# A change to a kernel

A Trainium2 kernel in Tile for eight cores. Each change is traced through the code before it is run; then its result is given, and at the end why.

## The inputs

From the reference program:

~~~python
D_MODEL = 1024
BATCH = 1
SEQ = 2048
DEPTH = 1
CHUNK = 64
N_META = 16
D_CONV = D_MODEL // 2
N_SB_HEADS = 8
SB_HEAD_DIM = 64
D_SB = N_SB_HEADS * SB_HEAD_DIM
D_MIX = D_CONV + D_SB
CONV_WIDTH = 31
Q_BLOCK = 128
D_IN_PROJ = 3 * D_CONV + 4 * D_SB
RMS_EPS = 1e-6
LN_EPS = 1e-5
kernel_name = "hymba_conformer_stickbreaking_trunk"
_drawn_inputs = setup_float32
def setup_float32(seed: int = 0) -> dict:
    key = jax.random.key(0)
    ks = jax.random.split(key, 12)
    f32 = jnp.float32
    nrm = lambda k, shape, s: jax.random.normal(k, shape, f32) * s
    return {
        "x": nrm(ks[0], (BATCH, SEQ, D_MODEL), 1.0),
        "meta_tokens": nrm(ks[1], (N_META, D_MODEL), 1.0),
        "pre_norm_g": 1.0 + nrm(ks[2], (DEPTH, D_MODEL), 0.02),
        "post_norm_g": 1.0 + nrm(ks[3], (DEPTH, D_MODEL), 0.02),
        "w_in": nrm(ks[4], (DEPTH, D_MODEL, D_IN_PROJ), D_MODEL ** -0.5),
        "conv_w": nrm(ks[5], (DEPTH, CONV_WIDTH, D_CONV), CONV_WIDTH ** -0.5),
        "conv_b": nrm(ks[6], (DEPTH, D_CONV), 0.02),
        "conv_ln_g": 1.0 + nrm(ks[7], (DEPTH, D_CONV), 0.02),
        "conv_ln_b": nrm(ks[8], (DEPTH, D_CONV), 0.02),
        "w_pw2": nrm(ks[9], (DEPTH, D_CONV, D_CONV), D_CONV ** -0.5),
        "b_pw2": nrm(ks[10], (DEPTH, D_CONV), 0.02),
        "w_out": nrm(ks[11], (DEPTH, D_MIX, D_MODEL), D_MIX ** -0.5),
    }
def setup_float32(seed=0):
    import zlib
    import numpy as np
    out = dict(_drawn_inputs(seed))
    spreads = {}
    factors = {'post_norm_g': 4.248,
     'conv_b': 3.023,
     'conv_ln_g': 4.783,
     'conv_ln_b': 5.923,
     'b_pw2': 3.341}
    for name, (base, spread) in spreads.items():
        noise = np.random.default_rng([zlib.crc32(name.encode()), seed]).standard_normal(out[name].shape)
        drawn = base * np.exp(spread * noise) if base else spread * noise
        out[name] = __import__('jax').numpy.asarray(drawn.astype(out[name].dtype))
    for name, factor in factors.items():
        out[name] = (out[name] * factor).astype(out[name].dtype)
    return out
def setup_inputs():
    return {k: jnp.asarray(v).astype(jnp.bfloat16) for k, v in setup_float32(0).items()}
~~~

## The kernel

This version passes the check below.

~~~python
import ml_dtypes
import numpy as np
import concourse.bass as bass
from concourse import mybir
DT = mybir.dt
ALU = mybir.AluOpType
AF = mybir.ActivationFunctionType
BF = DT.bfloat16
F32 = DT.float32
GROUPS = [list(range(8))]
NB = 16
A_BLKS = 8
B1 = 4
B2 = 3
KPAD = 128
def input_shard_spec():
    return {}
def _bf(a):
    return np.asarray(a, dtype=np.float32).astype(ml_dtypes.bfloat16)
def _consts():
    ident = np.eye(128, dtype=np.float32)
    q = np.arange(128)[:, None]
    k = np.arange(128)[None, :]
    neg = np.where(k < q, 0.0, -30000.0).astype(np.float32)
    m32 = (np.arange(128)[:, None] % 32 == np.arange(32)[None, :]).astype(np.float32)
    ones = np.full((128, 128), 1.0 / 512.0, np.float32)
    cst = np.concatenate([ident, neg, m32, ones], axis=1)
    sel = np.zeros((8, 76, 76), np.float32)
    for r in range(8):
        sel[r] = np.eye(76)
        if r == 0:
            sel[r, 0:30, 0:30] = 0
            for j in range(16):
                sel[r, 60 + j, 14 + j] = 1.0
    return _bf(cst), _bf(sel.reshape(8 * 76, 76))
def kernel(tc, ins, outs):
    nc = tc.nc
    out = outs[0]
    out2 = out[0]
    x = ins["x"][0]
    w_in = ins["w_in"][0]
    cst_np, sel_np = _consts()
    cst_d = nc.inline_tensor(cst_np, name="cst_tab")
    sel_d = nc.inline_tensor(sel_np, name="sel_tab")
    pid = nc.sync.partition_id()
    pidv = nc.vector.partition_id()
    pida = nc.scalar.partition_id()
    from contextlib import ExitStack
    es = ExitStack()
    P1 = es.enter_context(tc.tile_pool(name="const", bufs=1))
    W3 = es.enter_context(tc.tile_pool(name="work", bufs=3))
    W2 = es.enter_context(tc.tile_pool(name="work2", bufs=2))
    PZ = es.enter_context(tc.tile_pool(name="pz", bufs=2, space=bass.MemoryType.PSUM))
    PT = es.enter_context(tc.tile_pool(name="pt", bufs=2, space=bass.MemoryType.PSUM))
    PM = es.enter_context(tc.tile_pool(name="pm", bufs=3, space=bass.MemoryType.PSUM))
    PO = es.enter_context(tc.tile_pool(name="po", bufs=1, space=bass.MemoryType.PSUM))
    ET = mybir.EngineType
    es.enter_context(tc.manual_schedule(engines={ET.PE, ET.Activation, ET.DVE}))
    es.enter_context(nc.allow_non_contiguous_dma(reason="small strided loads"))
    def t1(shape, dt, name, tag=None):
        return P1.tile(shape, dt, name=name, tag=tag or name)
    def after(d, first):
        tc.add_manual_dep(d.ins, first.ins.name, mybir.DependencyInfo(mybir.DependencyClass.Sync, mybir.DependencyReason.DATA), reason="dma order")
    umT = t1([128, 8, 128], BF, "umT")
    nc.gpsimd.memset(umT[:], 0.0)
    warm = t1([1, 8], F32, "warm")
    nc.vector.memset(warm[:], 0.0)
    nc.scalar.activation(out=warm[:], in_=warm[:], func=AF.Sigmoid)
    xo = t1([128, 2, 1024], BF, "xo")
    hm = t1([76, 1024], BF, "hm", "T3")
    xv = x.rearrange("(b r p) d -> p r b d", b=2, r=8, p=128)
    nc.sync.dma_start(out=xo[:, 0, :], in_=xv[:, bass.ds(pid, 1), 0, :].rearrange("p r d -> p (r d)"))
    nc.sync.dma_start(out=xo[:, 1, :], in_=xv[:, bass.ds(pid, 1), 1, :].rearrange("p r d -> p (r d)"))
    nc.sync.dma_start(out=hm[0:30, :], in_=x[bass.ds((pid * 128 + 2018) % 2048, 30), :])
    nc.sync.dma_start(out=hm[30:60, :], in_=x[bass.ds(pid * 128 + 994, 30), :])
    cst = t1([128, 416], BF, "cst")
    nc.scalar.dma_start(out=cst[:], in_=cst_d[:, :])
    ident = cst[:, 0:128]
    negm = cst[:, 128:256]
    m32 = cst[:, 256:288]
    ones = cst[:, 288:416]
    vrow = t1([24, 128], BF, "vrow")
    nc.scalar.dma_start(out=vrow[0:8, :], in_=ins["pre_norm_g"][0].rearrange("(a p) -> a p", p=128))
    nc.gpsimd.dma_start(out=hm[60:76, :], in_=ins["meta_tokens"][:, :])
    for j, nm in enumerate(("conv_b", "conv_ln_g", "conv_ln_b", "b_pw2")):
        nc.gpsimd.dma_start(out=vrow[8 + 4 * j:12 + 4 * j, :], in_=ins[nm][0].rearrange("(a p) -> a p", p=128))
    wnat = t1([31, 512], BF, "wnat")
    nc.gpsimd.dma_start(out=wnat[:], in_=ins["conv_w"][0])
    wglu = t1([128, 8, 1536], BF, "wglu", "G")
    wv_ = w_in.rearrange("(k p) n -> p k n", p=128)
    wqkvg = t1([128, 8, 256], BF, "wqkvg")
    for j in range(4):
        q, i = (nc.sync, pid) if j < 2 else (nc.scalar, pida)
        q.dma_start(out=wqkvg[:, :, 64 * j:64 * j + 64], in_=wv_[:, :, bass.ds(i * 64 + 1536 + 512 * j, 64)])
    sel = t1([76, 76], BF, "sel")
    nc.sync.dma_start(out=sel[:], in_=sel_d[bass.ds(pid * 76, 76), :])
    nc.sync.dma_start(out=wglu[:, :, 512:768], in_=wv_[:, :, 512:768])
    wpw2 = t1([128, 4, 512], BF, "wpw2")
    pgb = t1([128, 1024], BF, "pgb")
    pgb2 = t1([128, 512], BF, "pgb2")
    xrB = t1([128, 2, 512], BF, "xrB")
    xrC = t1([128, 1024], BF, "xrC")
    def late_loads(first):
        after(nc.sync.dma_start(out=wpw2[:], in_=ins["w_pw2"][0].rearrange("(k p) n -> p k n", p=128)), first)
        after(nc.sync.dma_start(out=pgb[:], in_=ins["post_norm_g"][0:1, :].to_broadcast([128, 1024])), first)
        for h in range(2):
            after(nc.sync.dma_start(out=pgb2[64 * h:64 * h + 64, :], in_=ins["post_norm_g"][0:1, 512 * h:512 * h + 512].to_broadcast([64, 512])), first)
        for b in range(NB - A_BLKS):
            for h in range(2):
                p, c = 64 * h + 16 * (b % 4), b // 4
                after(nc.sync.dma_start(out=xrB[p:p + 16, c, :], in_=x[bass.ds(pid * 16 + 128 * (A_BLKS + b), 16), 512 * h:512 * h + 512]), first)
        after(nc.sync.dma_start(out=xrC[:], in_=x[128 * 15:2048, :]), first)
    vec = t1([128, 24], F32, "vec")
    g8 = t1([128, 8], F32, "g8")
    convb, lng, lnb, bpw = (vec[:, 8 + 4 * j:12 + 4 * j] for j in range(4))
    vps = PM.tile([128, 8], BF, name="vps", tag="m")
    nc.tensor.transpose(vps[:, :], vrow[0:8, :], ident[0:8, 0:8])
    nc.scalar.activation(out=g8[:], in_=vps[:], func=AF.Copy, scale=32.0)
    mhalf = t1([128, 4], F32, "mhalf")
    nc.gpsimd.memset(mhalf[:], -0.5)
    ss = t1([128, 5], F32, "ss")
    rs = t1([128, 3], F32, "rs")
    un = t1([128, 2, 1024], BF, "un", "T1")
    junkh = t1([128, 1024], BF, "junkh", "T5")
    def rstd(c, m, s2=None):
        a2 = 1024e-6 if s2 is None else ss[0:m, s2:s2 + 1]
        nc.vector.tensor_scalar(out=rs[0:m, c:c + 1], in0=ss[0:m, c:c + 1], scalar1=a2, scalar2=None if s2 is None else 1024e-6, op0=ALU.add, **({} if s2 is None else {"op1": ALU.add}))
        return nc.gpsimd.tensor_tensor(out=rs[0:m, c:c + 1], in0=rs[0:m, c:c + 1], in1=mhalf[0:m, 0:1], op=ALU.pow)
    uh = t1([76, 1024], BF, "uh", "T4")
    for b in range(2):
        nc.scalar.activation(out=un[:, b, 0:512], in_=xo[:, b, 0:512], func=AF.Square, accum_out=ss[:, b:b + 1])
        nc.vector.scalar_tensor_tensor(out=un[:, b, 512:1024], in0=xo[:, b, 512:1024], scalar=1.0, in1=xo[:, b, 512:1024], op0=ALU.mult, op1=ALU.mult, accum_out=ss[:, 3 + b:4 + b])
        rstd(b, 128, 3 + b)
    nc.scalar.activation(out=junkh[0:76, :], in_=hm[:], func=AF.Square, accum_out=ss[0:76, 2:3])
    nc.vector.tensor_scalar(out=un[:, 0, :], in0=xo[:, 0, :], scalar1=rs[:, 0:1], scalar2=None, op0=ALU.mult)
    nc.vector.tensor_scalar(out=un[:, 1, :], in0=xo[:, 1, :], scalar1=rs[:, 1:2], scalar2=None, op0=ALU.mult)
    rs_done = rstd(2, 76)
    def late_pool(inst):
        after(inst, rs_done)
    uT = t1([128, 2, 8, 128], BF, "uT")
    uall = [t1([128, 8, 1024], BF, f"uall{b}") for b in range(2)]
    uT_done, uT_act = {}, {}
    def norm_t(b):
        pt = PT.tile([128, 8, 128], BF, name="pt", tag="pt")
        pt2 = PM.tile([128, 8, 128], BF, name="pt2", tag="m")
        for k in range(8):
            nc.tensor.transpose((pt if k < 5 else pt2)[:, k, :], un[:, b, 128 * k:128 * k + 128], ident)
        uT_done[b] = nc.vector.tensor_tensor(out=uT[:, b, 0:5, :], in0=pt[:, 0:5, :], in1=g8[:, 0:5].unsqueeze(2).to_broadcast([128, 5, 128]), op=ALU.mult)
        for k in range(5, 8):
            uT_act[b] = nc.scalar.activation(out=uT[:, b, k, :], in_=pt2[:, k, :], func=AF.Copy, scale=g8[:, k:k + 1])
    def gather_u(b):
        with tc.collective(replica_groups=GROUPS, shared_outs=[uall[b][:]], sems=1, stream=f"u{b}") as cc:
            inc = cc.remote_dma_broadcast_einops(uall[b][:], uT[:, b, :, :].rearrange("p k t -> p (k t)"), remote_sem=cc.sems[0], repeat="R p f -> S p R f")
            cc.wait_inc(cc.sems[0], inc, acquire=[uall[b][:]])
    def load_glu(lo, hi, *firsts):
        d = nc.sync.dma_start(out=wglu[:, :, lo:hi], in_=wv_[:, :, lo:hi])
        for f in firsts:
            after(d, f)
        return d
    norm_t(0)
    gather_u(0)
    nc.vector.tensor_scalar(out=uh[:], in0=hm[:], scalar1=rs[0:76, 2:3], scalar2=None, op0=ALU.mult)
    norm_t(1)
    load_b = load_glu(768, 1024, uT_done[0], uT_act[0])
    load_glu(0, 512, uT_done[0], uT_act[0])
    mark = nc.gpsimd.memset(uall[1][0:1, 0, 0:8], 0.0)
    after(mark, load_b)
    gather_u(1)
    uav = [uall[b][:].rearrange("p r (k t) -> p r k t", k=8) for b in range(2)]
    def pe_warm(n):
        wm = PZ.tile([128, 512], F32, name="wm", tag="z")
        for _ in range(n):
            nc.tensor.matmul(wm[:, 0:256], ident, cst[:, 0:256], start=True, stop=True)
    pe_warm(6)
    ph = PM.tile([128, 8, 60], F32, name="ph", tag="m")
    pm = PM.tile([128, 8, 16], F32, name="pm", tag="m")
    for k in range(8):
        nc.tensor.matmul(ph[:, k, :], uh[:, 128 * k:128 * k + 128], sel[:, 0:60], start=True, stop=True)
        nc.tensor.matmul(pm[:, k, :], uh[:, 128 * k:128 * k + 128], sel[:, 60:76], start=True, stop=True)
    uhT = t1([128, 8, 60], BF, "uhT")
    nc.vector.tensor_tensor(out=uhT[:], in0=ph[:], in1=g8[:].unsqueeze(2).to_broadcast([128, 8, 60]), op=ALU.mult)
    nc.vector.tensor_tensor(out=umT[:, :, 112:128], in0=pm[:], in1=g8[:].unsqueeze(2).to_broadcast([128, 8, 16]), op=ALU.mult)
    xs = t1([128, 4, 2, 160], BF, "xs")
    late_pool(nc.gpsimd.memset(xs[:, :, :, 158:160], 0.0))
    sgb = t1([128, 4, 2, 158], BF, "sgb")
    X = t1([128, 4, 1280], BF, "X", "X")
    def glu_mm(half, cb):
        pg = PM.tile([128, 2, 158], F32, name="pg", tag="m")
        ws = [wglu[:, k, half + 128 * cb: half + 128 * cb + 128] for k in range(8)]
        for k in range(8):
            nc.tensor.matmul(pg[:, :, 30:158], ws[k], uT[:, :, k, :], start=(k == 0), stop=False, skip_group_check=True)
            if k == 4:
                yield pg
        for k in range(8):
            nc.tensor.matmul(pg[:, :, 0:30], ws[k], uhT[:, k, :].rearrange("p (s t) -> p s t", s=2), start=False, stop=(k == 7), skip_group_check=True)
    def glu_b():
        for cb in range(4):
            for pg in glu_mm(512, cb):
                pass
            nc.scalar.activation(out=sgb[:, cb, :, :], in_=pg[:], func=AF.Sigmoid)
            yield
    def glu_a():
        pg = None
        for cb in range(5):
            if cb:
                last = nc.vector.tensor_tensor(out=xs[:, cb - 1, :, 0:158], in0=pg[:], in1=sgb[:, cb - 1, :, :], op=ALU.mult)
            if cb < 4:
                for pg in glu_mm(0, cb):
                    yield
                yield
        xf = xs[:].rearrange("p c s t -> p (c s t)")
        for r in range(4):
            for g in range(4):
                q = nc.gpsimd if g == 0 or (g == 1 and r < 2) else nc.sync
                q.dma_start(out=X[32 * r:32 * r + 32, g, 0:1276], in_=xf[32 * g:32 * g + 32, r:r + 1276])
        late_loads(last)
        yield
    GB = glu_b()
    next(GB)
    wrep = t1([31, 16, 4, 32], BF, "wrep", "T2")
    late_pool(nc.gpsimd.tensor_copy(wrep[:], wnat[:].rearrange("p (g c) -> p g c", c=32).unsqueeze(2).to_broadcast([31, 16, 4, 32])))
    wps = PM.tile([128, 16, 32], F32, name="wps", tag="m")
    for g in range(16):
        nc.tensor.matmul(wps[:, g, :], wrep[:, g, :, :].rearrange("p f c -> p (f c)"), ident[0:31, 0:32], start=True, stop=True)
    wsel = t1([128, 16, 8], BF, "wsel")
    for r in range(4):
        nc.vector.tensor_copy(wsel[32 * r:32 * r + 32, :, :], wps[32 * r:32 * r + 32, :, :].rearrange("p g (d f) -> p g d f", f=4)[:, :, :, r])
    WD = t1([128, 128, 32], BF, "WD", "WD")
    for c in range(4):
        nc.gpsimd.tensor_tensor(out=WD[:, 32 * c:32 * c + 32, :], in0=wsel[:].rearrange("p g d -> p (g d)")[:, 32 * c:32 * c + 32].unsqueeze(2).to_broadcast([128, 32, 32]),
                                in1=m32.unsqueeze(1).to_broadcast([128, 32, 32]), op=ALU.mult)
    vps2 = PM.tile([128, 24], BF, name="vps2", tag="m")
    nc.tensor.transpose(vps2[:, :], vrow[:], ident[0:24, 0:24])
    nc.scalar.copy(vec[:, 8:24], vps2[:, 8:24])
    qk = t1([128, 2048], BF, "qk")
    kT = t1([128, KPAD + 2048], BF, "kT")
    after(nc.gpsimd.memset(kT[64:128, :], 0.0), uT_done[1])
    vv = t1([128, 17, 64], BF, "vv")
    gs = t1([128, 16, 64], BF, "gs")
    next(GB)
    pkm = PM.tile([128, 16], F32, name="pkm", tag="m")
    for k in range(8):
        nc.tensor.matmul(pkm[0:64, :], wqkvg[:, k, 64:128], umT[:, k, 112:128], start=(k == 0), stop=(k == 7))
    nc.vector.tensor_copy(kT[0:64, 112:128], pkm[0:64, :])
    pvm = PM.tile([128, 64], F32, name="pvm", tag="m")
    for k in range(8):
        nc.tensor.matmul(pvm[:], umT[:, k, :], wqkvg[:, k, 128:192], start=(k == 0), stop=(k == 7))
    nc.vector.tensor_copy(vv[:, 0, :], pvm[:])
    proj_done = {}
    def proj(j):
        b, r0 = j // 2, 4 * (j % 2)
        pq = PM.tile([128, 512], F32, name="pq", tag="m")
        for k in range(8):
            nc.tensor.matmul(pq[:], wqkvg[:, k, 0:128], uav[b][:, r0:r0 + 4, k, :], start=(k == 0), stop=(k == 7))
            if k % 2 == 1:
                yield
        nc.scalar.copy(kT[0:64, KPAD + 512 * j:KPAD + 512 * j + 512], pq[64:128, :])
        proj_done[j] = nc.scalar.copy(qk[:, 512 * j:512 * j + 512], pq[:])
        pv = PM.tile([128, 4, 128], F32, name="pv", tag="m")
        for i in range(4):
            for k in range(8):
                nc.tensor.matmul(pv[:, i, :], uav[b][:, r0 + i, k, :], wqkvg[:, k, 128:256], start=(k == 0), stop=(k == 7))
            yield
        nc.scalar.copy(vv[:, 1 + 4 * j:5 + 4 * j, :], pv[:, :, 0:64])
        sg = W2.tile([128, 4, 64], F32, name="sg")
        nc.scalar.activation(out=sg[:], in_=pv[:, :, 64:128], func=AF.Sigmoid)
        nc.vector.tensor_tensor(out=gs[:, 4 * j:4 * j + 4, :], in0=pv[:, :, 64:128], in1=sg[:], op=ALU.mult)
        yield
    NA = 3
    abufs = []
    for i in range(NA):
        ab = t1([128, KPAD + 2048], BF, f"ab{i}")
        late_pool(nc.gpsimd.memset(ab[:, 0:112], 0.0))
        abufs.append(ab)
    PB = [t1([128, 2072], F32, f"PB{i}") for i in range(2)]
    for pb_ in PB:
        late_pool(nc.gpsimd.memset(pb_[:, 2064:2065], 1.0))
    sA = t1([64, 8, 128], BF, "sA")
    sB1 = t1([64, 8, B1 * 16], BF, "sB1")
    sB2 = t1([64, 8, 64], BF, "sB2")
    late_pool(nc.gpsimd.memset(sB2[:], 0.0))
    fold = t1([128, 2, 64], F32, "fold")
    for h in range(2):
        late_pool(nc.gpsimd.tensor_tensor(out=fold[:, h, :], in0=ident[:, 0:64], in1=ident[:, 64:128], op=ALU.add))
    sC = t1([16, 4, 128], BF, "sC")
    rA = t1([128, 4, 128], BF, "rA")
    rB1 = t1([128, 4, B1 * 16], BF, "rB1")
    rB2 = t1([128, 4, 64], BF, "rB2")
    rC = t1([128, 4, 128], BF, "rC")
    def chunks(i):
        n = i + 1
        res = []
        while n > 0:
            if n > 4:
                c = 4
            elif n == 4:
                c = 2
            else:
                c = n
            res.append(c)
            n -= c
        return res
    class Chunk:
        pass
    seq = []
    for i in range(NB):
        hi = KPAD + 128 * (i + 1)
        cl = chunks(i)
        done = 0
        for ci, n in enumerate(cl):
            c = Chunk()
            c.i, c.first, c.last, c.hi = i, ci == 0, ci == len(cl) - 1, hi
            c.lo_b = hi - 128 * n
            c.lo = c.lo_b - 16 if c.last else c.lo_b
            c.w = c.hi - c.lo
            c.base = KPAD + 128 * (i + 1) - 2064
            c.b0 = c.lo_b // 128 - (1 if c.last else 0)
            c.nb = n + (1 if c.last else 0)
            c.j0, done = done, done + c.nb
            seq.append(c)
            hi = c.lo_b
    ob = PO.tile([128, 512], F32, name="ob")
    oblk = [ob[:, 64 * i:64 * i + 64] for i in range(2)]
    def st_z(c):
        z = PZ.tile([128, 512], F32, name="z", tag="z")
        nc.tensor.matmul(z[:, 0:c.w], qk[:, 128 * c.i:128 * c.i + 128], kT[:, c.lo:c.hi], start=True, stop=not c.first, skip_group_check=True)
        if c.first:
            nc.tensor.matmul(z[:, c.w - 128:c.w], ident, negm, start=False, stop=True, skip_group_check=True)
        c.s = W3.tile([128, 512], F32, name="s")
        nc.scalar.activation(out=c.s[:, 0:c.w], in_=z[:, 0:c.w], func=AF.Sigmoid, scale=-0.125)
    def st_scan(c):
        ab, Pb = abufs[c.i % NA], PB[c.i % 2]
        a0, a1 = c.lo - c.base, c.hi - c.base
        s = c.s
        nc.vector.tensor_tensor_scan(out=Pb[:, a0:a1][:, ::-1], data0=s[:, 0:c.w][:, ::-1], data1=s[:, 0:c.w][:, ::-1],
                                     initial=(1.0 if c.first else Pb[:, a1:a1 + 1]), op0=ALU.mult, op1=ALU.bypass)
        (nc.vector if c is seq[-1] else nc.gpsimd).tensor_tensor(out=ab[:, c.lo:c.hi], in0=Pb[:, a0 + 1:a1 + 1], in1=Pb[:, a0:a1], op=ALU.subtract)
    sb_done = {}
    def st_T(c, dn):
        ab = abufs[c.i % NA] if c else None
        pt = PT.tile([128, 8, 128], BF, name="pt", tag="pt")
        if c:
            for j in range(c.nb):
                nc.tensor.transpose(pt[:, j, :], ab[:, 128 * (c.b0 + j):128 * (c.b0 + j) + 128], ident)
        if dn:
            i = dn.i
            if i < 15:
                ps = pt[0:64, 7, :]
                pe_last = nc.tensor.transpose(ps, dn.so[:], ident)
            else:
                ps = pt[0:16, 4:8, :]
                for q in range(4):
                    pe_last = nc.tensor.transpose(ps[:, q, :], dn.so[:, 16 * q:16 * q + 16], ident)
        if c:
            c.aT = W3.tile([128, 5, 128], BF, name="aT")
            ev = nc.scalar.copy(c.aT[:, 0:c.nb, :], pt[:, 0:c.nb, :])
            if dn:
                after(ev, pe_last)
        if dn:
            if i < A_BLKS:
                nc.scalar.copy(sA[:, i, :], ps)
            elif i < 15:
                b, sB = (i - A_BLKS, sB1) if i < A_BLKS + B1 else (i - A_BLKS - B1, sB2)
                sb_done[i] = nc.scalar.copy(sB[:, :, 16 * b:16 * b + 16], ps.rearrange("d (s t) -> d s t", t=16))
            else:
                nc.scalar.copy(sC[:], ps)
    so_done = {}
    def st_av(c):
        o = oblk[c.i % 2]
        for j in range(c.nb):
            mm = nc.tensor.matmul(o, c.aT[:, j, :], vv[:, c.b0 + j, :], start=(c.j0 + j == 0), stop=(c.last and j == c.nb - 1), skip_group_check=True)
            if c.j0 + j == 0 and c.i:
                after(mm, so_done[c.i - 1])
    def st_so(c):
        i = c.i
        c.so = W2.tile([128, 64], BF, name="so")
        so_done[i] = nc.vector.tensor_tensor(out=c.so[:], in0=oblk[i % 2], in1=gs[:, i, :], op=ALU.mult)
    sent = {}
    def exch(dst, src, stream, rearrange=None, repeat=None, sizes=None, first=None):
        with tc.collective(replica_groups=GROUPS, shared_outs=[dst], sems=1, stream=stream) as cc:
            (recv,) = cc.sems
            inc = cc.remote_dma_broadcast_einops(dst, src, remote_sem=recv, rearrange=rearrange, repeat=repeat, sizes=sizes)
            sent[stream] = cc.last_trigger
            if first is not None:
                tc.add_manual_dep(cc.last_trigger.ins, first.ins.name, mybir.DependencyInfo(mybir.DependencyClass.NoSync, mybir.DependencyReason.DATA), reason="send order")
            cc.wait_inc(recv, inc, acquire=[dst])
    cT = t1([128, 2, 4, 128], BF, "cT")
    call = t1([128, 8, 512], BF, "call", "WD")
    def conv_path():
        yy = t1([128, 4, 2, 256], BF, "yy", "T1")
        pc = None
        for cb in range(5):
            if cb:
                nc.scalar.activation(out=yy[:, cb - 1, 0, :], in_=pc[:].rearrange("p s t -> p (s t)"), func=AF.Identity, bias=convb[:, cb - 1:cb])
                nc.scalar.activation(out=yy[:, cb - 1, 1, :], in_=pc[:].rearrange("p s t -> p (s t)"), func=AF.Square, bias=convb[:, cb - 1:cb])
            if cb == 4:
                break
            pc = PM.tile([128, 2, 128], F32, name="pc", tag="m")
            for d in range(8):
                for g in range(4):
                    nc.tensor.matmul(pc[32 * g:32 * g + 32, :, :], WD[:, (cb * 4 + g) * 8 + d, :],
                                     X[:, g, 320 * cb:320 * cb + 320].rearrange("p (s t) -> p s t", s=2)[:, :, 4 * d:4 * d + 128], start=(d == 0), stop=(d == 7),
                                     tile_position=(0, 32 * g), skip_group_check=True)
                if d % 4 == 3:
                    yield
        yield
        pst = PM.tile([128, 2, 256], F32, name="pst", tag="m")
        for cb in range(4):
            nc.tensor.matmul(pst[:].rearrange("p a t -> p (a t)"), ones, yy[:, cb, :, :].rearrange("p a t -> p (a t)"), start=(cb == 0), stop=(cb == 3))
        yield
        mu2 = t1([128, 2, 256], F32, "mu2")
        mub = t1([128, 256], BF, "mub")
        nc.scalar.activation(out=mu2[:, 0, :], in_=pst[:, 0, :], func=AF.Square)
        mu_done = nc.scalar.copy(mub[:], pst[:, 0, :])
        after(nc.vector.tensor_tensor(out=mu2[:, 1, :], in0=pst[:, 1, :], in1=mu2[:, 0, :], op=ALU.subtract), mu_done)
        yield
        vd = t1([128, 2], F32, "vd")
        vj = t1([128, 128], BF, "vj")
        for sg_ in range(2):
            nc.vector.scalar_tensor_tensor(out=vj[:], in0=mu2[:, 1, 128 * sg_:128 * sg_ + 128], scalar=0.0, in1=ident, op0=ALU.max, op1=ALU.mult, accum_out=vd[:, sg_:sg_ + 1])
        vr = t1([128, 2], F32, "vr")
        nc.vector.tensor_scalar(out=vr[:], in0=vd[:], scalar1=1e-5, scalar2=None, op0=ALU.add)
        nc.gpsimd.tensor_tensor(out=vr[:], in0=vr[:], in1=mhalf[:, 0:2], op=ALU.pow)
        yn = t1([128, 4, 256], BF, "yn", "T2")
        yn2 = t1([128, 4, 256], BF, "yn2", "T3")
        sl = t1([128, 4, 256], BF, "sl", "T4")
        lin = t1([128, 4, 256], BF, "lin", "T5")
        cs = t1([128, 4, 256], BF, "cs")
        dd = t1([128, 2, 128], BF, "dd")
        rb = t1([128, 256], BF, "rb")
        nc.vector.tensor_tensor(out=yn[:], in0=yy[:, :, 0, :], in1=mub[:].unsqueeze(1).to_broadcast([128, 4, 256]), op=ALU.subtract)
        yield
        for sg_ in range(2):
            nc.vector.tensor_scalar(out=dd[:, sg_, :], in0=ident, scalar1=vr[:, sg_:sg_ + 1], scalar2=512.0, op0=ALU.mult, op1=ALU.mult)
        yield
        prl = PM.tile([128, 256], F32, name="prl", tag="m")
        nc.tensor.matmul(prl[:], ones, dd[:].rearrange("p s t -> p (s t)"), start=True, stop=True)
        nc.scalar.copy(rb[:], prl[:])
        yield
        nc.vector.tensor_tensor(out=yn2[:], in0=yn[:], in1=rb[:].unsqueeze(1).to_broadcast([128, 4, 256]), op=ALU.mult)
        yield
        for h in range(3):
            if h:
                nc.vector.tensor_tensor(out=cs[:, 2 * h - 2:2 * h, :], in0=lin[:, 2 * h - 2:2 * h, :], in1=sl[:, 2 * h - 2:2 * h, :], op=ALU.mult)
            if h < 2:
                for cb in (2 * h, 2 * h + 1):
                    nc.scalar.activation(out=sl[:, cb, :], in_=yn2[:, cb, :], func=AF.Sigmoid, scale=lng[:, cb:cb + 1], bias=lnb[:, cb:cb + 1])
                    nc.vector.tensor_scalar(out=lin[:, cb, :], in0=yn2[:, cb, :], scalar1=lng[:, cb:cb + 1], scalar2=lnb[:, cb:cb + 1], op0=ALU.mult, op1=ALU.add)
            yield
        pp = None
        for co in range(5):
            if co:
                nc.vector.scalar_tensor_tensor(out=cT[:, :, co - 1, :], in0=pp[:], scalar=bpw[:, co - 1:co], in1=gate[:, co - 1, :, :], op0=ALU.add, op1=ALU.mult)
            if co == 4:
                break
            pp = PM.tile([128, 2, 128], F32, name="pp", tag="m")
            for k in range(4):
                nc.tensor.matmul(pp[:], wpw2[:, k, 128 * co:128 * co + 128], cs[:, k, :], start=(k == 0), stop=(k == 3))
            yield
        exch(call[:], cT[:, 1, :, :].rearrange("p c t -> p (c t)"), "c", repeat="R p f -> S p R f")
        yield
    gate = t1([128, 4, 2, 128], BF, "gate")
    def gate_path():
        pg = None
        for cb in range(5):
            if cb:
                sg = W2.tile([128, 2, 128], F32, name="sgt")
                nc.scalar.activation(out=sg[:], in_=pg[:], func=AF.Sigmoid)
                nc.vector.tensor_tensor(out=gate[:, cb - 1, :, :], in0=pg[:], in1=sg[:], op=ALU.mult)
            if cb == 4:
                break
            pg = PM.tile([128, 2, 128], F32, name="pgt", tag="m")
            for k in range(8):
                nc.tensor.matmul(pg[:], wglu[:, k, 1024 + 128 * cb:1024 + 128 * cb + 128], uT[:, :, k, :], start=(k == 0), stop=(k == 7))
                if k % 4 == 3:
                    yield
        nc.sync.dma_start(out=woc, in_=ins["w_out"][0, 0:512, :].rearrange("(k p) n -> p k n", p=128))
        wosv = ins["w_out"][0, 512:1024, :].rearrange("(h q l) n -> h l q n", h=8, q=4, l=16)
        for h in range(8):
            nc.sync.dma_start(out=wos[16 * h:16 * h + 16, :, :], in_=wosv[h])
        yield
    def outproj(cl, rs_, xres, y, res, tail):
        pz = [PM.tile([128, 512], F32, name="po", tag="m") for _ in range(2)]
        for k in range(4):
            for h in range(2):
                nc.tensor.matmul(pz[h][:], cl(k), woc[:, k, 512 * h:512 * h + 512], start=(k == 0), stop=False)
                if tail or h:
                    yield
        sq = W2.tile([128, 2], F32, name="sq")
        tt = W2.tile([128, 1024], BF, name="tt")
        r = W2.tile([128, 1], F32, name="rr")
        def square(h):
            return nc.scalar.activation(out=tt[:, 512 * h:512 * h + 512], in_=pz[h][:], func=AF.Square, scale=1.0 / 32, accum_out=sq[:, h:h + 1])
        def scaled(h):
            return nc.vector.tensor_tensor(out=tg[:, 512 * h:512 * h + 512], in0=pz[h][:], in1=pgb[:, 512 * h:512 * h + 512], op=ALU.mult)
        if tail:
            tg = t1([128, 1024], BF, "tg", "T1")
        for h in range(2):
            for k in range(4):
                nc.tensor.matmul(pz[h][:], rs_[:, k, :], wos[:, k, 512 * h:512 * h + 512], start=False, stop=(k == 3))
                if k % 2 and not tail:
                    yield
            done = square(h)
            if tail and h == 0:
                after(scaled(0), done)
        yield
        nc.vector.tensor_scalar(out=r[:], in0=sq[:, 0:1], scalar1=sq[:, 1:2], scalar2=1e-6, op0=ALU.add, op1=ALU.add)
        nc.gpsimd.tensor_tensor(out=r[:], in0=r[:], in1=mhalf[:, 0:1], op=ALU.pow)
        yield
        if tail:
            scaled(1)
            nc.scalar.activation(out=tt[:, 512:1024], in_=tg[:, 512:1024], func=AF.Copy, scale=r[:, 0:1])
            nc.vector.scalar_tensor_tensor(out=tt[:, 0:512], in0=tg[:, 0:512], scalar=r[:, 0:1], in1=xres[:, 0:512], op0=ALU.mult, op1=ALU.add)
            res(tt, 0)
            nc.vector.tensor_tensor(out=tt[:, 512:1024], in0=tt[:, 512:1024], in1=xres[:, 512:1024], op=ALU.add)
            res(tt, 1)
        else:
            for h in range(2):
                nc.scalar.activation(out=tt[:, 512 * h:512 * h + 512], in_=pz[h][:], func=AF.Copy, scale=r[:, 0:1])
            yield
            nc.vector.tensor_tensor(out=tt[:, 0:512], in0=tt[:, 0:512], in1=pgb[:, 0:512], op=ALU.mult)
            for h in range(2):
                c = slice(512 * h, 512 * h + 512)
                if h:
                    yield
                    nc.vector.tensor_tensor(out=tt[:, c], in0=tt[:, c], in1=pgb[:, c], op=ALU.mult)
                nc.vector.tensor_tensor(out=y[:, c], in0=tt[:, c], in1=xres[:, c], op=ALU.add)
        yield
    def outproj_b(cl, rs_, xres, y, tail):
        pz = PM.tile([128, 512], F32, name="po", tag="m")
        for k in range(4):
            for h in range(2):
                nc.tensor.matmul(pz[64 * h:64 * h + 64, :], cl(k), woc[:, k, 512 * h:512 * h + 512], start=(k == 0), stop=False, tile_position=(0, 64 * h), skip_group_check=True)
            if k % 2 == 1:
                yield
        for k in range(4):
            for h in range(2):
                nc.tensor.matmul(pz[64 * h:64 * h + 64, :], rs_[:, k, :], wos[:, k, 512 * h:512 * h + 512], start=False, stop=(k == 3), tile_position=(0, 64 * h), skip_group_check=True)
            if k % 2 == 1:
                yield
        sq = W2.tile([128, 2], F32, name="sq")
        tt = W2.tile([128, 512], BF, name="tt")
        r = W2.tile([128, 1], F32, name="rr")
        nc.scalar.activation(out=tt[:], in_=pz[:], func=AF.Square, scale=1.0 / 32, accum_out=sq[:, 0:1])
        yield
        pf = (PZ if tail else PM).tile([128, 512], F32, name="pf", tag="z" if tail else "m")[:, 0:1]
        nc.tensor.matmul(pf, fold[:].rearrange("p h t -> p (h t)"), sq[:, 0:1], start=True, stop=True)
        nc.vector.tensor_scalar(out=r[:], in0=pf, scalar1=1e-6, scalar2=None, op0=ALU.add)
        nc.gpsimd.tensor_tensor(out=r[:], in0=r[:], in1=mhalf[:, 0:1], op=ALU.pow)
        yield
        if tail:
            nc.vector.tensor_tensor(out=tt[:], in0=pz[:], in1=pgb2[:], op=ALU.mult)
            nc.vector.scalar_tensor_tensor(out=y[:], in0=tt[:], scalar=r[:, 0:1], in1=xres, op0=ALU.mult, op1=ALU.add)
        else:
            nc.scalar.activation(out=tt[:], in_=pz[:], func=AF.Copy, scale=r[:, 0:1])
            yield
            nc.vector.tensor_tensor(out=tt[:], in0=tt[:], in1=pgb2[:], op=ALU.mult)
            nc.vector.tensor_tensor(out=y[:], in0=tt[:], in1=xres, op=ALU.add)
        yield
    yA = t1([128, 1024], BF, "yA")
    yB1 = t1([128, 512], BF, "yB1", "T3")
    yB2 = t1([128, 512], BF, "yB2", "T5")
    yAall_ = t1([128, 8, 1024], BF, "yAall_", "uall0")
    yBall_ = t1([128, B1 + B2, 1024], BF, "yBall_", "uall1")
    yAall = yAall_[:]
    yB1all, yB2all = yBall_[:, 0:B1, :], yBall_[:, B1:B1 + B2, :]
    cB = t1([128, 4, 8, 16], BF, "cB")
    callv = call[:].rearrange("p r (c t) -> p r c t", c=4)
    wo = t1([128, 8, 1024], BF, "wo", "G")
    woc, wos = wo[:, 0:4, :], wo[:, 4:8, :]
    def drain(g):
        for _ in g:
            pass
    def copy_c():
        nc.vector.tensor_copy(cB[:], callv[:, :, :, bass.ds(pidv * 16, 16)].rearrange("p b c t -> p c b t"))
        yield
    def send_a():
        exch(rA[:], sA[:].rearrange("d s t -> d (s t)"), "s", rearrange="R (q l) (S f) -> S (R l) q f", sizes={"q": 4, "l": 16})
        yield
    def send_b(r, sb):
        exch(r[:], sb[:].rearrange("d s t -> d (s t)"), "s", rearrange="R (q l) (S f) -> S (R l) q f", sizes={"q": 4, "l": 16})
        yield
    def send_c():
        exch(rC[:].rearrange("p q t -> p (q t)"), sC[:].rearrange("l q t -> l (q t)"), "s", repeat="R l f -> S (R l) f")
        yield
    def halves(t):
        return [t[:, :, 512 * h:512 * h + 512] for h in range(2)]
    def send_y(name, yall, parts, rows, repeat, sizes=None, joint=False, behind=None):
        rows = rows.rearrange("(b p) d -> p b d", p=128)
        if joint:
            with tc.collective(replica_groups=GROUPS, shared_outs=[yall], sems=1, stream=f"{name}0") as cc:
                inc = sum(cc.remote_dma_broadcast_einops(d, s_, remote_sem=cc.sems[0], repeat=repeat, sizes=sizes) for d, s_ in zip(halves(yall), parts))
                cc.wait_inc(cc.sems[0], inc, acquire=[yall])
            yield
            for h in range(2):
                st = nc.sync.dma_start(out=halves(rows)[h], in_=halves(yall)[h])
                if h:
                    after(st, sb_done[A_BLKS + B1 + B2 - 1])
            yield
            return
        for h in range(2):
            exch(halves(yall)[h], parts[h], f"{name}{h}", repeat=repeat, sizes=sizes, first=sent.get(behind))
            if h == 0:
                yield
        for h in range(2):
            nc.sync.dma_start(out=halves(rows)[h], in_=halves(yall)[h])
        yield
    def send_yb(yall, y, b0, n, **kw):
        return send_y(f"yb{b0}_", yall, [y[64 * h:64 * h + 16 * n, :] for h in range(2)], out2[128 * b0:128 * (b0 + n), :], "R (b t) f -> S (R t) b f", {"b": n, "t": 16}, **kw)
    def store_c(y, h):
        nc.scalar.dma_start(out=out2[1920:2048, 512 * h:512 * h + 512], in_=y[:, 512 * h:512 * h + 512])
    P = [proj(j) for j in range(4)]
    GA, GT, CV = glu_a(), gate_path(), conv_path()
    OA = outproj(lambda k: cT[:, 0, k, :], rA[:], xo[:, 0, :], yA, None, False)
    OB1 = outproj_b(lambda k: cB[:, k, 0:4, :].rearrange("p b t -> p (b t)"), rB1[:], xrB[:, 0, :], yB1, False)
    OB2 = outproj_b(lambda k: cB[:, k, 4:8, :].rearrange("p b t -> p (b t)"), rB2[:], xrB[:, 1, :], yB2, True)
    OC = outproj(lambda k: callv[:, 7, k, :], rC[:], xrC[:], None, store_c, True)
    CC, SA, SB1, SB2, SC, SYA = copy_c(), send_a(), send_b(rB1, sB1), send_b(rB2, sB2), send_c(), send_y("ya", yAall, [yA[:, 512 * h:512 * h + 512] for h in range(2)], out2[0:1024, :], "R p f -> S p R f", behind="s")
    SYB1, SYB2 = send_yb(yB1all, yB1, A_BLKS, B1, joint=True), send_yb(yB2all, yB2, A_BLKS + B1, B2, behind="s")
    plan = {}
    def at(g, *ticks):
        for t in ticks:
            plan.setdefault(t, []).append(g)
    early = {}
    def pre(g, *ticks):
        for t in ticks:
            early.setdefault(t, []).append(g)
    at(GB, 0, 0, 0)
    at(GA, 0, 0, 0, 0, 1, 1, 1, 1, 2)
    at(P[1], 1, 2, 2, 2, 3, 3, 3, 4, 4)
    at(P[2], 4, 4, 5, 5, 5, 6, 6, 6, 7)
    at(CV, 7, 7, 7, 8, 8, 8, 9, 9, 9)
    at(CV, *range(10, 19))
    at(GT, 10, 11, 11, 12, 12, 13, 13, 14, 14)
    at(P[3], 15, 15, 16, 16, 17, 17, 18, 18, 19)
    at(SA, 18)
    at(CV, 19, 20, 21, 22, 23)
    at(OA, 22, 23, 24, 24, 25, 25, 26, 26, 27)
    pre(OA, 28, 30, 31, 32)
    at(CC, 27)
    at(SB1, 31)
    at(SYA, 31, 32)
    at(OB1, 29, 30, 34, 35, 35)
    pre(OB1, 37, 38, 39)
    at(SYB1, 39, 43)
    at(OB2, 38, 39)
    at(SB2, 43)
    at(OC, 43, 43, 44)
    at(OB2, 46, 47, 47)
    at(SC, 48)
    at(OB2, 48)
    at(OC, 48, 48, 48, 48, 48)
    at(OB2, 49)
    at(SYB2, 50, 50)
    at(OC, 51, 52, 53, 54)
    LAG = 3
    pe_warm(8)
    drain(P[0])
    load_glu(1024, 1536, proj_done[0])
    nch = len(seq)
    for t in range(nch + LAG + 3):
        cur, told, vold, dn = (seq[t - d] if 0 <= t - d < nch else None for d in (0, LAG, LAG + 1, LAG + 2))
        dn = dn if dn and dn.last else None
        if cur:
            st_z(cur)
        if vold and t <= nch:
            st_av(vold)
        if told or dn:
            st_T(told, dn)
        if vold and t > nch:
            st_av(vold)
        if vold and vold.last:
            st_so(vold)
        for g in early.pop(t, ()):
            next(g, None)
        if cur:
            st_scan(cur)
        for g in plan.pop(t, ()):
            next(g, None)
    for t in sorted({*plan, *early}):
        for g in early.get(t, []) + plan.get(t, []):
            next(g, None)
    for g in [*P, GB, GA, GT, CV, CC, OA, OB1, OB2, OC, SA, SB1, SB2, SC, SYA, SYB1, SYB2]:
        assert next(g, None) is None
    es.close()
~~~

## The check

Each version is built for the chip and then run in the instruction-level simulator with its race detector on. The run must end, and the outputs must be finite and agree with the reference within bounds. A version can fail by a data race, a semaphore race, a deadlock, NaN or inf, wrong values, a read of memory that it has not written, or a refusal by the build. The simulator fills memory that was never written with NaN and refuses most reads of bytes that still belong to an earlier tile. Tile gives a tile its slot at its first write; tiles of one tag take their slots in the order in which the code first writes them, while other ready work may be reordered; a deadlock over slots is found when the kernel is built. The race detector takes semaphore waits and drains, with what follows from them, as order. Queue order serves between TensorE's matmuls and transposes, except in the row-tile case below; on another engine it does not order a compute instruction's write after an earlier compute instruction's read, whatever the distance. It also counts as data races, when nothing orders them, two engines on one PSUM bank and 32-partition quadrant, reads included; two matmuls from different row tiles of one tiling mode into one bank and quadrant; and two Pool instructions in which different Q7 cores both read or both write the same 16 partitions, the cores being counted from each operand's start partition. A wait on an engine's compute instruction covers its earlier compute instructions. Most reads of SBUF or PSUM bytes last written under another tensor's name are refused, padding included.

## Change 1, to the kernel above

~~~diff
--- before.py
+++ after.py
@@ -282,7 +282,8 @@
     fold = t1([128, 2, 64], F32, "fold")
     for h in range(2):
         late_pool(nc.gpsimd.tensor_tensor(out=fold[:, h, :], in0=ident[:, 0:64], in1=ident[:, 64:128], op=ALU.add))
-    sC = t1([16, 4, 128], BF, "sC")
+    sC = t1([64, 128], BF, "sC")
+    gsT = t1([64, 3, 128], BF, "gsT")
     rA = t1([128, 4, 128], BF, "rA")
     rB1 = t1([128, 4, B1 * 16], BF, "rB1")
     rB2 = t1([128, 4, 64], BF, "rB2")
@@ -321,6 +322,8 @@
             hi = c.lo_b
     ob = PO.tile([128, 512], F32, name="ob")
     oblk = [ob[:, 64 * i:64 * i + 64] for i in range(2)]
+    TB = {A_BLKS + B1 - 1: 0, A_BLKS + B1 + B2 - 1: 1, NB - 1: 2}
+    oT = {i: ob[0:64, 128 + 128 * n:256 + 128 * n] for i, n in TB.items()}
     def st_z(c):
         z = PZ.tile([128, 512], F32, name="z", tag="z")
         nc.tensor.matmul(z[:, 0:c.w], qk[:, 128 * c.i:128 * c.i + 128], kT[:, c.lo:c.hi], start=True, stop=not c.first, skip_group_check=True)
@@ -335,7 +338,6 @@
         nc.vector.tensor_tensor_scan(out=Pb[:, a0:a1][:, ::-1], data0=s[:, 0:c.w][:, ::-1], data1=s[:, 0:c.w][:, ::-1],
                                      initial=(1.0 if c.first else Pb[:, a1:a1 + 1]), op0=ALU.mult, op1=ALU.bypass)
         (nc.vector if c is seq[-1] else nc.gpsimd).tensor_tensor(out=ab[:, c.lo:c.hi], in0=Pb[:, a0 + 1:a1 + 1], in1=Pb[:, a0:a1], op=ALU.subtract)
-    sb_done = {}
     def st_T(c, dn):
         ab = abufs[c.i % NA] if c else None
         pt = PT.tile([128, 8, 128], BF, name="pt", tag="pt")
@@ -344,13 +346,8 @@
                 nc.tensor.transpose(pt[:, j, :], ab[:, 128 * (c.b0 + j):128 * (c.b0 + j) + 128], ident)
         if dn:
             i = dn.i
-            if i < 15:
-                ps = pt[0:64, 7, :]
-                pe_last = nc.tensor.transpose(ps, dn.so[:], ident)
-            else:
-                ps = pt[0:16, 4:8, :]
-                for q in range(4):
-                    pe_last = nc.tensor.transpose(ps[:, q, :], dn.so[:, 16 * q:16 * q + 16], ident)
+            ps = pt[0:64, 7, :]
+            pe_last = nc.tensor.transpose(ps, dn.so[:], ident)
         if c:
             c.aT = W3.tile([128, 5, 128], BF, name="aT")
             ev = nc.scalar.copy(c.aT[:, 0:c.nb, :], pt[:, 0:c.nb, :])
@@ -359,20 +356,33 @@
         if dn:
             if i < A_BLKS:
                 nc.scalar.copy(sA[:, i, :], ps)
-            elif i < 15:
+            else:
                 b, sB = (i - A_BLKS, sB1) if i < A_BLKS + B1 else (i - A_BLKS - B1, sB2)
-                sb_done[i] = nc.scalar.copy(sB[:, :, 16 * b:16 * b + 16], ps.rearrange("d (s t) -> d s t", t=16))
-            else:
-                nc.scalar.copy(sC[:], ps)
-    so_done = {}
+                nc.scalar.copy(sB[:, :, 16 * b:16 * b + 16], ps.rearrange("d (s t) -> d s t", t=16))
+    so_done, sb_done = {}, {}
+    def gate_T(*blks):
+        for i in blks:
+            pg = PM.tile([128, 128], BF, name="pgT", tag="m")
+            nc.tensor.transpose(pg[0:64, :], gs[:, i, :], ident)
+            yield
+            nc.scalar.copy(gsT[:, TB[i], :], pg[0:64, :])
     def st_av(c):
         o = oblk[c.i % 2]
         for j in range(c.nb):
-            mm = nc.tensor.matmul(o, c.aT[:, j, :], vv[:, c.b0 + j, :], start=(c.j0 + j == 0), stop=(c.last and j == c.nb - 1), skip_group_check=True)
+            if c.i in TB:
+                mm = nc.tensor.matmul(oT[c.i], vv[:, c.b0 + j, :], c.aT[:, j, :], start=(c.j0 + j == 0), stop=(c.last and j == c.nb - 1), skip_group_check=True)
+            else:
+                mm = nc.tensor.matmul(o, c.aT[:, j, :], vv[:, c.b0 + j, :], start=(c.j0 + j == 0), stop=(c.last and j == c.nb - 1), skip_group_check=True)
             if c.j0 + j == 0 and c.i:
                 after(mm, so_done[c.i - 1])
     def st_so(c):
         i = c.i
+        if i in TB:
+            b, dst = (i - A_BLKS, sB1) if i < A_BLKS + B1 else (i - A_BLKS - B1, sB2)
+            dst = sC[:] if i == NB - 1 else dst[:, :, 16 * b:16 * b + 16]
+            split = (lambda a: a) if i == NB - 1 else (lambda a: a.rearrange("d (s t) -> d s t", t=16))
+            so_done[i] = sb_done[i] = nc.vector.tensor_tensor(out=dst, in0=split(oT[i]), in1=split(gsT[:, TB[i], :]), op=ALU.mult)
+            return
         c.so = W2.tile([128, 64], BF, name="so")
         so_done[i] = nc.vector.tensor_tensor(out=c.so[:], in0=oblk[i % 2], in1=gs[:, i, :], op=ALU.mult)
     sent = {}
@@ -581,7 +591,7 @@
         exch(r[:], sb[:].rearrange("d s t -> d (s t)"), "s", rearrange="R (q l) (S f) -> S (R l) q f", sizes={"q": 4, "l": 16})
         yield
     def send_c():
-        exch(rC[:].rearrange("p q t -> p (q t)"), sC[:].rearrange("l q t -> l (q t)"), "s", repeat="R l f -> S (R l) f")
+        exch(rC[:], sC[:], "s", repeat="R (q l) t -> S (R l) q t", sizes={"q": 4, "l": 16})
         yield
     def halves(t):
         return [t[:, :, 512 * h:512 * h + 512] for h in range(2)]
@@ -615,6 +625,7 @@
     OB1 = outproj_b(lambda k: cB[:, k, 0:4, :].rearrange("p b t -> p (b t)"), rB1[:], xrB[:, 0, :], yB1, False)
     OB2 = outproj_b(lambda k: cB[:, k, 4:8, :].rearrange("p b t -> p (b t)"), rB2[:], xrB[:, 1, :], yB2, True)
     OC = outproj(lambda k: callv[:, 7, k, :], rC[:], xrC[:], None, store_c, True)
+    GG = gate_T(*TB)
     CC, SA, SB1, SB2, SC, SYA = copy_c(), send_a(), send_b(rB1, sB1), send_b(rB2, sB2), send_c(), send_y("ya", yAall, [yA[:, 512 * h:512 * h + 512] for h in range(2)], out2[0:1024, :], "R p f -> S p R f", behind="s")
     SYB1, SYB2 = send_yb(yB1all, yB1, A_BLKS, B1, joint=True), send_yb(yB2all, yB2, A_BLKS + B1, B2, behind="s")
     plan = {}
@@ -638,16 +649,17 @@
     at(OA, 22, 23, 24, 24, 25, 25, 26, 26, 27)
     pre(OA, 28, 30, 31, 32)
     at(CC, 27)
-    at(SB1, 31)
+    at(GG, 20, 21, 22, 23)
+    at(SB1, 30)
     at(SYA, 31, 32)
     at(OB1, 29, 30, 34, 35, 35)
     pre(OB1, 37, 38, 39)
     at(SYB1, 39, 43)
     at(OB2, 38, 39)
-    at(SB2, 43)
+    at(SB2, 42)
     at(OC, 43, 43, 44)
     at(OB2, 46, 47, 47)
-    at(SC, 48)
+    at(SC, 47)
     at(OB2, 48)
     at(OC, 48, 48, 48, 48, 48)
     at(OB2, 49)
@@ -660,7 +672,7 @@
     nch = len(seq)
     for t in range(nch + LAG + 3):
         cur, told, vold, dn = (seq[t - d] if 0 <= t - d < nch else None for d in (0, LAG, LAG + 1, LAG + 2))
-        dn = dn if dn and dn.last else None
+        dn = dn if dn and dn.last and dn.i not in TB else None
         if cur:
             st_z(cur)
         if vold and t <= nch:
@@ -680,6 +692,6 @@
     for t in sorted({*plan, *early}):
         for g in early.get(t, []) + plan.get(t, []):
             next(g, None)
-    for g in [*P, GB, GA, GT, CV, CC, OA, OB1, OB2, OC, SA, SB1, SB2, SC, SYA, SYB1, SYB2]:
+    for g in [*P, GG, GB, GA, GT, CV, CC, OA, OB1, OB2, OC, SA, SB1, SB2, SC, SYA, SYB1, SYB2]:
         assert next(g, None) is None
     es.close()
~~~

### Trace

1. Hunks in order.
   - `sC` becomes [64,128], and `gsT` [64,3,128] BF is new.
   - `TB`/`oT` name columns 128:512 of bank `ob`.
   - `sb_done` moves.
   - `st_T` loses its block-15 branch.
   - `gate_T` is new and takes PM tiles `pgT` of tag "m".
   - `st_av` swaps operands for blocks 11, 14 and 15.
   - `st_so` multiplies straight into `sB1`, `sB2` or `sC`.
   - `send_c` has a new einops pattern.
   - `GG` is created. `at(GG, 20, 21, 22, 23)` is added, and SB1, SB2 and SC each move one tick earlier.
   - `dn` skips TB blocks, and the closing list gains `GG`.

2. Space and bank. `TB` is {11:0, 14:1, 15:2}, so `oT` covers columns 128:256, 256:384 and 384:512. The last ends at 512 fp32, exactly 2 KiB. `gsT` adds 768 bytes per partition, and `sC` shrinks from 1024 to 256 bytes. Net growth is negligible.

3. Operands of the swapped matmul. `vv[:, b, :]` is [128,64] stationary and `c.aT[:, j, :]` is [128,128] moving. The output is [64,128] fp32 and `oT` is `ob[0:64, ...]`. The product is the transpose of the old one, so the shapes agree.

4. Can a `start=True` in bank `ob` destroy another open group? The Trainium skill's PSUM page says a first matmul clears the bits of the whole bank in the quadrants it writes. Block 11 starts only under `after(mm, so_done[c.i - 1])`, that is after block 10's product was read. Block 12 in turn waits on `so_done[11]`, which the TB branch of `st_so` sets. One group is open at a time, and the same wait keeps DVE's read away from PE's next write to the bank. Closed.

5. `st_so` in the TB branch: `in0` is PSUM at partitions 0:64, `in1` is `gsT` in SBUF, and the output is BF in SBUF. There is one PSUM input, which is legal for VectorE. For block 11, b=3 gives `sB1[:, :, 48:64]`; for block 14, b=2 gives `sB2[:, :, 32:48]`. The split views are [64,8,16] on all three operands.

6. Timing of the sends. The chunk counts per block are 1,1,1,2,2,2,2,3,3,3,3,4,4,4,4,5, total 44. Block 11 ends at sequence index 26, so its `vold` tick is 30. Block 14 ends at 38 (tick 42) and block 15 at 43 (tick 47). `st_so` runs before the plan in a tick, so SB1 at 30, SB2 at 42 and SC at 47 follow the writers. `sb_done[14]` exists at tick 42, before SYB1's second step at 43.

7. Is `gs` written before `gate_T` reads it? `proj(3)` has nine yields and nine ticks, ending at 19, where `gs[:, 12:16, :]` is written. GG starts at 20. The four steps of GG are: transpose 11; copy 11 and transpose 14; copy 14 and transpose 15; copy 15 and end. All three slices of `gsT` are in place long before tick 30.

8. `send_c`: [64,128] with partitions (q l) goes to (R l) q t, with q=4, l=16 and R=8 giving 128 rows, as `rC` [128,4,128] needs. The source order (q l) matches the d index of the transposed output. How the einops helper lowers it is not printed.

9. PM has `bufs=3` for tag "m". Which other tiles of the tag are alive at ticks 20 to 23? The CV steps are counted first. Four conv blocks give 8 yields, then come 9 (after the loop), 10 (`pst`), 11, 12, 13, 14 (`prl`), 15, and 16–18 (the h loop). The ticks 7,7,7,8,8,8,9,9,9 and 10..18 make 18 calls. So tick 19 writes `pp0`, 20 does the product of `pp0` and writes `pp1`, 21 writes `pp2`, 22 writes `pp3`, and 23 reads `pp3` through `scalar_tensor_tensor` and sends.

10. Order inside a tick follows the `at` calls: CV, then OA (ticks 22 on), then GG. The tag's first writes are therefore:
   - tick 19: pp0
   - tick 20: pp1, pgT11
   - tick 21: pp2, pgT14
   - tick 22: pp3, po0, po1, pgT15

   OA's first step writes both `po` tiles, because with `tail` false the first yield comes only at k=0, h=1.

11. Slots run by hand.
   - pp0, pp1 and pgT11 take the three slots.
   - pp2 reuses pp0's (product at tick 20).
   - pgT14 takes one freed by pp1's product or by the copy of pgT11.
   - pp3 takes the remaining free one.
   - po0 takes pp2's, since the product of pp2 precedes pp3 in tick 22.
   - po1 finds pp3, pgT14 and po0 alive, so it needs the ACT copy of pgT14. That copy stands later in tick 22 but on ACT, behind only work whose PE inputs are already issued. po1 gets its slot.

12. pgT15 now needs a slot while pp3, po0 and po1 are alive. po0 and po1 are read by `square(h)`, after OA's later matmuls at ticks 23 to 27, and read again at the `AF.Copy` scaling. Those matmuls stand behind pgT15's transpose on PE. Only pp3 is left, and its reader is the DVE `scalar_tensor_tensor` in CV's step at tick 23.

13. Can that reader run while PE waits? At tick 23 the loop calls `st_z(cur)`, later `st_scan(cur)`, and only then the plan with CV. 23 < 44, so `cur` exists. The DVE scan of tick 23 reads `c.s`, written by ACT's Sigmoid from `z`, whose matmul PE issues after pgT15's transpose. `manual_schedule` lists PE, Activation and DVE, which by its name keeps the code's order on each. The circle is then: transpose of pgT15 → release of pp3 → DVE product at tick 23 → DVE scan 23 → Sigmoid 23 → z matmul 23 → PE behind the transpose.

14. Did the earlier version meet this? Its tag "m" sequence at tick 22 was pp3, po0, po1: exactly three. The next "m" tile was OB1's at tick 29, after `pre(OA, 28)`. The added third `pgT` is the fourth live tile. pgT11 and pgT14 fit; only block 15's fails.

15. Weighing: bank `ob`, the send ticks and the operand shapes hold. The slot circle does not depend on timing; it follows from code order on PE and DVE. The remaining doubt is whether the scheduler may move the DVE product ahead of the scan, which the named manual engines speak against. The forecast is a deadlock over tag "m", found while the kernel is built.

Verdict before the run: it deadlocks (chance of passing: 10 in 100).

### Result

The version deadlocked.

~~~text
concourse.bass_interp.DeadlockException: Deadlock detected!
Tile pgT_1384 (needed by I-1385, InstMatmult from kernel.py::366) is waiting for a slot of tag 'm' of pool 'pm' (bufs=3); all of that tag's slots are held by po_1379, po_1380, pp_1374.
If the tiles on a line above must be live at the same time, raise bufs= for their tag or give some of them another tag.
Core 0, ins I-1387, InstMatmult from kernel.py::329 deadlocked waiting for instruction I-1385, InstMatmult from kernel.py::366 to start in instruction I-1387
Core 0, ins I-1388, InstMatmult from kernel.py::331 deadlocked waiting for instruction I-1387, InstMatmult from kernel.py::329 to start in instruction I-1388
Core 0, ins I-1390, InstActivation from kernel.py::333 deadlocked waiting for instruction I-1387, InstMatmult from kernel.py::329 to complete in instruction I-1390
Core 0, ins I-1390, InstActivation from kernel.py::333 deadlocked waiting for instruction I-1388, InstMatmult from kernel.py::331 to complete in instruction I-1390
Core 0, ins I-1391, InstMatmult from kernel.py::375 deadlocked waiting for instruction I-1388, InstMatmult from kernel.py::331 to start in instruction I-1391
Core 0, ins I-1392, InstMatmult from kernel.py::375 deadlocked waiting for instruction I-1391, InstMatmult from kernel.py::375 to start in instruction I-1392
Core 0, ins I-1393, InstMatmult from kernel.py::375 deadlocked waiting for instruction I-1392, InstMatmult from kernel.py::375 to start in instruction I-1393
Core 0, ins I-1395, InstMatmult from kernel.py::346 deadlocked waiting for instruction I-1393, InstMatmult from kernel.py::375 to start in instruction I-1395
Core 0, ins I-1396, InstMatmult from kernel.py::346 deadlocked waiting for instruction I-1395, InstMatmult from kernel.py::346 to start in instruction I-1396
Core 0, ins I-1397, InstMatmult from kernel.py::346 deadlocked waiting for instruction I-1395, InstMatmult from /opt
~~~

## Trying a fix

Steps 12 and 13 found this: pgT_1384 is block 15's `pgT` at tick 22, and the holders po_1379, po_1380 and pp_1374 are po0, po1 and pp3. A repair must place that transpose and its copy before OA takes two slots; `gs` permits this from tick 19.

~~~diff
--- before.py
+++ after.py
@@ -650,5 +650,5 @@
     pre(OA, 28, 30, 31, 32)
     at(CC, 27)
-    at(GG, 20, 21, 22, 23)
+    at(GG, 18, 19, 20, 21)
     at(SB1, 30)
     at(SYA, 31, 32)
~~~

The tag's order becomes pgT11, pp0, pgT14, pp1, pgT15, pp2, pp3, po0, po1. Each new tile finds at most two live ones, and pgT15 is copied in tick 21. Tick 19 runs P[3]'s last step before GG, so `gs` for block 14 is written first; block 11's is older. What remains is a hidden fault in the shared bank `ob` or in the new `send_c` pattern, whose form matches `send_yb`. Chance of passing: 85 in 100.

The patched version passed the check.

The run bears out the new tick order, and with it bank `ob` and `send_c` for the check; the patched version was not run on a chip. The patch cures the fault and gives up no part of the change. "A repair must place that transpose and its copy before OA" is false: with block 14's copy in its own step at tick 22, the transpose could follow CV's step at tick 23.

## Why change 1 failed

The rule is Tile's: a tile gets its slot at its first write, and where that write finds all slots of the tag held, it waits until a holder's last use is done. If the last reader of every holder waits for that write, through data or through the code's order on PE, ACT or DVE, no timing helps. Before the change, tick 22 first wrote exactly as many tiles of the tag as `bufs=3` allows. The build stops at the ordering of instructions, so there is no program.

The trace in hindsight. The forecast was right. Steps 10 to 13 decided it.

One detail of step 12 is false and changes nothing: OA's later matmuls run at ticks 23 to 26, and its step at tick 27 only issues `square(1)`. Recounted: 44 chunks, CV's 18 calls by tick 18, OA's nine by tick 27, P[3]'s nine by 19, and vold ticks 30, 42 and 47 all hold.

Step 13 took the meaning of `manual_schedule` from its name; the PE chain in the message bears it out for PE. For DVE it follows from `pp_1374` being still held: the matmuls that fill it stand before I-1385, so only the order on DVE keeps its reader back. Step 8 left the einops lowering unseen; the patched version keeps that `send_c` and passed, which settles it for the check. No second fault showed.

To carry over. When a step that first-writes a tile of a shared tag is added to a tick plan, list that tag's first writes around its ticks. Where a write finds all slots held, check that at least one holder's last reader does not wait for that write, be it through data or by standing, on a code-ordered engine, behind something that does. Check the tag's later first writes in the same way.
